# A change to a kernel

A Trainium2 kernel in raw Bass. Each change is traced through the code before it is run; then its result is given, and at the end why.

## The inputs

From the reference program:

~~~python
D_MODEL = 1024
BATCH = 1
SEQ = 2048
DEPTH = 1
D_MIX = D_MODEL
HG_HEADS = 4
HG_DK = 128
HG_DV = 128
HG_WIDTH = HG_HEADS * HG_DV
HG_CHUNK = 64
AT_HEADS = 8
AT_HEAD_DIM = 64
AT_WIDTH = AT_HEADS * AT_HEAD_DIM
DILATED_PATTERNS = ((128, 1), (512, 4), (2048, 16))
ATT_BLOCK = 128
ROPE_THETA = 10000.0
NORM_EPS = 1e-6
IN_SPLITS = (HG_HEADS * HG_DK, HG_HEADS * HG_DK, HG_WIDTH, HG_WIDTH,
             AT_WIDTH, AT_WIDTH, AT_WIDTH, AT_WIDTH)
IN_COLS = sum(IN_SPLITS)
kernel_name = "hgrn2_dilated_attn_parallel_hybrid"
_drawn_inputs = setup_inputs
def setup_inputs(seed: int = 0) -> dict:
    key = jax.random.key(seed)
    ks = jax.random.split(key, 8)
    x = jax.random.normal(ks[0], (BATCH, SEQ, D_MODEL), jnp.float32)
    norm_w = 1.0 + 0.02 * jax.random.normal(ks[1], (DEPTH, D_MODEL), jnp.float32)
    w_in = jax.random.normal(ks[2], (DEPTH, D_MODEL, IN_COLS), jnp.float32) * D_MODEL ** -0.5
    hgrn_lb_logits = 0.5 * jax.random.normal(ks[3], (DEPTH + 1, HG_HEADS * HG_DK), jnp.float32)
    hg_norm_w = 1.0 + 0.02 * jax.random.normal(ks[4], (DEPTH, HG_HEADS * HG_DV), jnp.float32)
    w_out = jax.random.normal(ks[5], (DEPTH, D_MIX, D_MODEL), jnp.float32) * D_MIX ** -0.5
    final_norm_w = 1.0 + 0.02 * jax.random.normal(ks[6], (D_MODEL,), jnp.float32)
    return {"x": x, "norm_w": norm_w, "w_in": w_in, "hgrn_lb_logits": hgrn_lb_logits,
            "hg_norm_w": hg_norm_w, "w_out": w_out, "final_norm_w": final_norm_w}
def setup_inputs(seed=0):
    import zlib
    import numpy as np
    out = dict(_drawn_inputs(seed))
    spreads = {}
    factors = {'norm_w': 4.613, 'hgrn_lb_logits': 2.71, 'hg_norm_w': 7.514, 'final_norm_w': 2.738}
    for name, (base, spread) in spreads.items():
        noise = np.random.default_rng([zlib.crc32(name.encode()), seed]).standard_normal(out[name].shape)
        drawn = base * np.exp(spread * noise) if base else spread * noise
        out[name] = __import__('jax').numpy.asarray(drawn.astype(out[name].dtype))
    for name, factor in factors.items():
        out[name] = (out[name] * factor).astype(out[name].dtype)
    return out
~~~

## The kernel

This version passes the check below. Parts that the changes do not touch are left out, as marked.

~~~python
from contextlib import ExitStack
import numpy as np
import concourse.bass as bass
from concourse import mybir
F32 = mybir.dt.float32
F32R = mybir.dt.float32r
I32 = mybir.dt.int32
ALU = mybir.AluOpType
ACT = mybir.ActivationFunctionType
P = 128
SEQ, D = 2048, 1024
KT_N = D // P
TILES = SEQ // P
HG_UNITS, AT_UNITS = 4, 4
UNITS = HG_UNITS + AT_UNITS
GC = 256
PIECES = 4
OUT_GROUPS = D // GC
X_SLOTS = 4
MX_SLOTS = 4
BLOCKS = 4
BT = SEQ // BLOCKS
CH = BT // P
HD = 64
EPS = 1e-6
PARTS = 3
LEVELS = 5
FILLS = 14
MASKED = -1e30
ONE = 1
HG_STEPS = ([("P", 0), ("K", 0), ("L", 0), ("P", 1)] + [("T", t) for t in range(5)]
# ... lines 32 to 35 left out
SPLIT_AT = {"prologue": (1, 4, 7, 10), "hgrn": (8, 10, 11, 13), "attention": (1, 4, 7, 10)}
def tiles_before(kind, b):
    return sum(k == "T" for k, _ in HG_STEPS[:HG_STEPS.index((kind, b))])
def odd_before(kind, b):
    return tiles_before(kind, b) // 2 * 2
def blocks_before(kind, tile):
    return sum(k == kind for k, _ in HG_STEPS[:HG_STEPS.index(("T", tile))])
# ... lines 43 to 85 left out
def build(nc, x, w_groups, norm_w, gate_g, lb_logits, final_w, rope, near_mask, far_mask, tri_masks, out):
    vg_dram = nc.dram_tensor("values_gates", (UNITS, SEQ, GC), F32, kind="Internal").ap()
    mixed_dram = nc.dram_tensor("mixed", (SEQ, D), F32, kind="Internal").ap()
    stat_dram = nc.dram_tensor("far_stats", (AT_UNITS, BLOCKS, BT * 4), F32, kind="Internal").ap()
    with ExitStack() as ctx:
        def sb(name, shape, dt=F32):
            return ctx.enter_context(nc.sbuf_tensor(name, shape, dt))
        def sem(name):
            return ctx.enter_context(nc.semaphore(name))
        bank = [ctx.enter_context(nc.psum_tensor(f"bank{i}", [P, 512], F32)) for i in range(8)]
# ... lines 96 to 102 left out
        sg_tile = [sb(f"sg_tile{s}", [P, P]) for s in range(2)]
        nw = sb("nw", [P, KT_N])
        ROOM = 14160
        room = sb("room", [P, ROOM])
        class Room:
            def __init__(self):
                self.at = 0
            def take(self, *shape):
                n = int(np.prod(shape))
                a = room[:, self.at:self.at + n]
                self.at += n
                assert self.at <= ROOM, self.at
                if len(shape) == 2:
                    a = a.rearrange("p (a b) -> p a b", a=shape[0])
                elif len(shape) == 3:
                    a = a.rearrange("p (a b c) -> p a b c", a=shape[0], b=shape[1])
                return a
# ... lines 120 to 180 left out
        def strip(half, k):
            return [half[:, k, s * D:(s + 1) * D] for s in range(2)]
# ... lines 183 to 192 left out
        lo_done, vz_ready, sig_done = sem("lo_done"), sem("vz_ready"), sem("sig_done")
        gate_done, gated, vg_stored0 = sem("gate_done"), sem("gated"), sem("vg_stored0")
# ... lines 195 to 202 left out
        passed_sp, passed_dve, passed_pool = sem("passed_sp"), sem("passed_dve"), sem("passed_pool")
# ... lines 204 to 227 left out
        fin_stored = [fin_stored0, fin_stored1]
        def dst_of(group_slot, part):
            return (wo_hi if part == 0 else wo_lo)[group_slot]
        def out_pieces(i, with_next):
            if with_next or not TILES - 7 <= i < TILES - 1:
                return []
            return [(2 * UNITS + 1 + z // PIECES, z % PIECES) for z in range(2 * (i - TILES + 7), 2 * (i - TILES + 8))]
        INTER = 8
        def qk_bank(i):
            return bank[7] if i in (1, 3) else bank[0]
        def vz_bank(t, beside):
            return {"prologue": (bank[7], bank[0]), "hgrn": (bank[7], bank[4]),
                    "attention": (bank[0] if t < INTER else bank[1], bank[0])}[beside][t % 2]
# ... lines 241 to 243 left out
        def _(sp):
            def after(semaphore, value):
                sp.wait_ge(semaphore, value)
                if not isinstance(value, int):
                    sp.sem_inc(passed_sp, 1)
            def load_piece(n, i):
                if not (isinstance(n, int) and 4 * n + i < 2):
                    after(lo_done, n * 4 + (i - 1))
                sp.dma_start(stage[i % 2][:, :, :],
                             w_groups[bass.ds(n, 1), :, 2 * i:2 * i + 2, :].rearrange("a p k c -> (a p) k c"))\
                    .then_inc(w_landed[i % 2], 16)
            def phase1_store(U, t):
                after(gated, U * 16 + (t + 1))
                sp.dma_start(vg_dram[bass.ds(U, 1), t * P:(t + 1) * P, :].rearrange("a t c -> (a t) c"),
                             vg_tile[t % 2][:, :]).then_inc(vg_stored[t % 2], 16)
# ... lines 259 to 263 left out
            def load_x(t):
                sp.dma_start(xt[t % X_SLOTS], x[t * P:(t + 1) * P, :]).then_inc(x_landed[t % X_SLOTS], 16)
# ... lines 266 to 286 left out
                def load_vg(b):
                    if b == 0:
                        after(vg_stored[0], u * 128 + 128)
                        after(vg_stored[1], u * 128 + 128)
                    after(out_stored[b % 2], u * 32 + (16 * (b // 2) + ONE))
                    src = vg_dram[bass.ds(u, 1), b * BT:(b + 1) * BT, :]
                    sp.dma_start(vg_blk[b % 2], src.rearrange("a (c t) n -> (a t) c n", c=CH))\
                        .then_inc(vg_loaded[b % 2], 16)
# ... lines 295 to 318 left out
            def load_mixed(t):
                sp.dma_start(mx[t % MX_SLOTS], mixed_dram[t * P:(t + 1) * P, :]).then_inc(mx_landed[t % MX_SLOTS], 16)
            def load_residual(t):
                sp.dma_start(xr[t % MX_SLOTS], x[t * P:(t + 1) * P, :]).then_inc(xr_landed[t % MX_SLOTS], 16)
            def attention(v, with_next):
                U = v + HG_UNITS
                T0 = v * TILES
                def load_near(g):
                    if g >= 2:
                        after(pv_mm, T0 + (4 * (g - 1) + 1 + ONE))
                    src = vg_dram[bass.ds(U, 1), g * BT:(g + 1) * BT, 0:P]
                    sp.dma_start(near_v[:, (4 * g) % 8:(4 * g) % 8 + 4, :],
                                 src.rearrange("a (c t) n -> (a t) c n", c=CH)).then_inc(nv_landed[g % 2], 16)
                def load_gate(g):
                    after(comb_stored, v * 64 + (16 * g + ONE))
                    src = vg_dram[bass.ds(U, 1), g * BT:(g + 1) * BT, P:GC]
                    sp.dma_start(gate, src.rearrange("a (c t) n -> (a t) c n", c=CH)).then_inc(gate_landed, 16)
# ... lines 336 to 406 left out
        def _(pe):
            def split_matmuls(dst, lhs_hi, lhs_lo, rhs_hi, rhs_lo, tiles=range(KT_N)):
                for k in tiles:
                    nc.tensor.matmul(dst, lhs_hi(k), rhs_hi(k), start=(k == 0), stop=False)
                    nc.tensor.matmul(dst, lhs_hi(k), rhs_lo(k), start=False, stop=False)
                    last = nc.tensor.matmul(dst, lhs_lo(k), rhs_hi(k), start=False, stop=(k == KT_N - 1))
                return last
            part_tiles = [range(0, 3), range(3, 6), range(6, KT_N)]
            def phase1_part(U, t, part):
                if part == 0:
                    if t == 0:
                        pe.wait_ge(lo_done, U * 8 + 4)
                        pe.wait_ge(roped_done, U * 16 - 16 * HG_UNITS)
                    elif t < INTER:
                        pe.wait_ge(sig_done, U * 16 + t)
                    elif t == INTER:
                        pe.wait_ge(s_taken, U * 64 - (64 * HG_UNITS - 4))
                    else:
                        pe.wait_ge(sig_done, U * 16 + (t - 1))
                sl = slice(t * P, (t + 1) * P)
                last = split_matmuls(vz_bank(t, "attention")[:, 0:GC],
                                     lambda k: u_hi[:, k, sl], lambda k: u_lo[:, k, sl],
                                     lambda k: w_hi[0][:, k, :], lambda k: w_lo[0][:, k, :], part_tiles[part])
                if part == PARTS - 1:
                    last.then_inc(vz_ready, 1)
            def phase1_tile(U, t, beside):
                if t == 0:
                    pe.wait_ge(lo_done, U * 8 + 4)
                if t >= 2:
                    pe.wait_ge(sig_done, U * 16 + (t - 1))
                if beside == "hgrn" and t % 2:
                    pe.wait_ge(kt_read, U * 4 + (blocks_before("M", t) - BLOCKS + ONE))
                sl = slice(t * P, (t + 1) * P)
                last = split_matmuls(vz_bank(t, beside)[:, 0:GC],
                                     lambda k: u_hi[:, k, sl], lambda k: u_lo[:, k, sl],
                                     lambda k: w_hi[0][:, k, :], lambda k: w_lo[0][:, k, :])
                last.then_inc(vz_ready, 1)
            pe.wait_ge(const_ready, 16 + 1)
            pe.sem_inc(lev_mm, LEVELS)
            def x_transposes(t):
                pe.wait_ge(xn_done, t + 1)
                if t >= 2:
                    pe.wait_ge(un_done, t - 1)
                for k in range(KT_N):
                    last = nc.tensor.transpose(bank[1 + 2 * (t % 2) + k // 4][:, (k % 4) * P:(k % 4 + 1) * P],
                                               xn[t % 2][:, k * P:(k + 1) * P], ident[:, :])
                last.then_inc(xT_done, 1)
# ... lines 454 to 461 left out
            with pe.Fori(0, HG_UNITS) as u:
                for kind, b in HG_STEPS:
                    if kind == "P":
                        if b == 0:
                            pe.wait_ge(lo_done, u * 8 + 8)
                            pe.wait_ge(sig_done, u * 16 + 16)
                        sl = slice(b * BT, (b + 1) * BT)
                        pe.wait_ge(q_read, u * 4 + (b + ONE))
# ... lines 470 to 475 left out
                    elif kind == "M":
                        pe.wait_ge(lev_ready, u * 4 + (b + 1 + ONE))
                        pe.wait_ge(kt_read, u * 4 + (b + ONE))
                        pe.wait_ge(sig_done, u * 16 + (16 + odd_before("M", b)))
                        for c in range(CH):
                            last = nc.tensor.transpose(bank[4][:, c * P:(c + 1) * P], kb[:, c * P:(c + 1) * P], ident[:, :])
# ... lines 482 to 516 left out
            def attention(v, with_next):
                U = v + HG_UNITS
                T0 = v * TILES
                for kind, i, part in attention_steps(with_next):
                    g, j = i // CH, i % CH
                    if kind == "X":
                        if i == 0 and part == 0:
                            pe.wait_ge(lo_done, U * 8 + 8)
                            pe.wait_ge(sig_done, U * 16 + 16)
                        elif part == 0 and i != 1:
                            pe.wait_ge(roped_done, T0 + (i if i >= 5 else i - 1))
                        sl = slice(i * P, (i + 1) * P)
                        last = split_matmuls(qk_bank(i)[:, 0:GC], lambda k: u_hi[:, k, sl], lambda k: u_lo[:, k, sl],
                                             lambda k: w_hi[1][:, k, :], lambda k: w_lo[1][:, k, :], part_tiles[part])
                        if part == PARTS - 1:
                            last.then_inc(qk_ready, 1)
                    elif kind == "Y":
# ... lines 534 to 598 left out
                        for f, src in enumerate((oT_near, oT_far)):
                            fill = v * (FILLS * 4) + (FILLS * g + 12 + f)
                            pe.wait_ge(pt_read, fill + 1)
                            for c in range(CH):
                                last = nc.tensor.transpose(bank[5 + f][:, c * P:(c + 1) * P], src[:, c * P:(c + 1) * P], ident[:, :])
                            last.then_inc(pt_mm, 1)
                    elif kind == "T":
                        phase1_part(U + 1, i, part)
            with pe.Fori(0, AT_UNITS - 1) as v:
                attention(v, True)
            attention(AT_UNITS - 1, False)
            pe.wait_ge(pt_read, FILLS * 4 * AT_UNITS + 2)
            pe.wait_ge(lo_done, 4 * (2 * UNITS + OUT_GROUPS))
            def mixed_transposes(t):
                pe.wait_ge(mx_landed[t % MX_SLOTS], 16 * (t // MX_SLOTS + 1))
                if t >= 2:
                    pe.wait_ge(mlo_done, t - 1)
                for k in range(KT_N):
                    last = nc.tensor.transpose(bank[1 + 2 * (t % 2) + k // 4][:, (k % 4) * P:(k % 4 + 1) * P],
                                               mx[t % MX_SLOTS][:, k * P:(k + 1) * P], ident[:, :])
                last.then_inc(mT_mm, 1)
            mixed_transposes(0)
            for t in range(TILES):
                if t + 1 < TILES:
                    mixed_transposes(t + 1)
                pe.wait_ge(mlo_done, t + 1)
                if t >= 2:
                    pe.wait_ge(hsum_done, t - 1)
                for n in range(OUT_GROUPS):
                    yb = (bank[5 + n // 2], (bank[7], bank[0])[n // 2])[t % 2]
                    last = split_matmuls(yb[:, (n % 2) * GC:(n % 2 + 1) * GC],
                                         lambda k: mT_hi[t % 2][:, k, :], lambda k: mT_lo[t % 2][:, k, :],
                                         lambda k: wo_hi[n][:, k, :], lambda k: wo_lo[n][:, k, :])
                last.then_inc(y_ready, 1)
        @block.scalar
        def _(act):
            def split_hi(n, i, slot):
                act.wait_ge(w_landed[i % 2], n * 32 + 16 * (i // 2 + 1))
                nc.scalar.copy(dst_of(slot, 0)[:, 2 * i:2 * i + 2, :], stage[i % 2][:, :, :]).then_inc(hi_done, 1)
            def phase1_tile(U, t, beside):
                vz = vz_bank(t, beside)
                act.wait_ge(vz_ready, U * 16 + (t + 1))
                if not (isinstance(U, int) and U == 0 and t < 2):
                    act.wait_ge(vg_stored[t % 2], U * 128 + 16 * (t // 2))
                nc.scalar.copy(vg_tile[t % 2][:, :], vz[:, 0:GC])
                nc.scalar.activation(sg_tile[t % 2][:, :], vz[:, P:GC], ACT.Sigmoid).then_inc(sig_done, 1)
                if t in SPLIT_AT[beside]:
                    if beside == "attention":
                        act.wait_ge(qk_ready, U * 16 - 16 * HG_UNITS)
                    elif beside == "hgrn":
                        act.wait_ge(f_ready, U * 4)
                    split_hi(2 * U + 1, SPLIT_AT[beside].index(t), 1)
            for step in range(TILES + 4):
                if step < TILES:
                    act.wait_ge(x_landed[step % X_SLOTS], 16 * (step // X_SLOTS + 1))
                    if step >= 1:
                        act.wait_ge(xsq_done, step)
                    nc.scalar.activation(xsq, xt[step % X_SLOTS], ACT.Square,
                                         accum_out=ss[:, step:step + 1]).then_inc(xsq_done, 1)
                t = step - 2
                if 0 <= t < TILES:
                    act.wait_ge(un_done, t + 1)
                    nc.scalar.copy(u_hi[:, :, t * P:(t + 1) * P], un[t % 2]).then_inc(uhi_done, 1)
                if step < 3:
                    for i in ((0,), (1, 2), (3,))[step]:
                        split_hi(0, i, 0)
                if step == 3:
                    act.wait_ge(lb_step, 2)
                    nc.scalar.activation(lb_in, lb_in, ACT.Exp).then_inc(lb_step, 1)
                if step >= 4:
                    phase1_tile(0, step - 4, "prologue")
            with act.Fori(0, HG_UNITS) as u:
                for kind, b in HG_STEPS:
                    if kind == "P":
                        if b == 0:
                            act.wait_ge(vz_ready, u * 16 + 16)
                            for i in (0, 1):
                                split_hi(2 * u + 2, i, 0)
                        act.wait_ge(q_ready, u * 4 + (b + 1))
                        act.wait_ge(q_read, u * 4 + (b + ONE))
                        nc.scalar.activation(sgq, bank[0][:, :], ACT.Sigmoid).then_inc(sq_done, 1)
                        if b == 0:
                            for i in (2, 3):
                                split_hi(2 * u + 2, i, 0)
                    elif kind == "K":
                        act.wait_ge(f_ready, u * 4 + (b + 1))
                        act.wait_ge(lev_ready, u * 4 + (b + ONE))
                        act.wait_ge(kt_mm, u * 4 + (b + ONE))
                        nc.scalar.activation(fb, bank[1][:, :], ACT.Sigmoid)
                        nc.scalar.activation(kb, bank[1][:, :], ACT.Sigmoid, scale=-1.0).then_inc(f_read, 1)
                    elif kind == "M":
                        act.wait_ge(kt_mm, u * 4 + (b + 1 + ONE))
# ... lines 691 to 702 left out
            def attention(v, with_next):
                U = v + HG_UNITS
                T0 = v * TILES
                for kind, i, part in attention_steps(with_next):
                    g, j = i // CH, i % CH
                    if kind == "Y":
                        act.wait_ge(yT_mm, T0 + (i + 1 + ONE))
                        if i == 0:
                            act.wait_ge(s_ready, T0 * 4 + ONE)
                        elif j == 0 and g >= 2:
                            act.wait_ge(s_ready, T0 * 4 + (16 * (g - 1) + ONE))
                        nc.scalar.activation(qT[g % 2][:, j * P:(j + 1) * P], bank[1][:, 0:P], ACT.Copy, scale=-(HD ** -0.5))
                        nc.scalar.copy(kT[:, i * P:(i + 1) * P], bank[1][:, P:2 * P]).then_inc(yT_read, 1)
                    elif kind in ("N", "R"):
                        lo = P if i == 0 else 0
                        for n in ((0, 1) if kind == "N" else (2, 3)):
                            h = n % 2
                            act.wait_ge(s_taken, T0 * 4 + (4 * i + n + 1 + 4))
                            buf = p_near[:, h, lo:] if n < 2 else p_far[:, h, 0:P * (g + 1)]
                            stt = (st_near if n < 2 else st_far)[g % 2]
                            nc.scalar.activation(buf, buf, ACT.Exp, scale=-1.0, bias=stt[:, j, h:h + 1],
                                                 accum_out=stt[:, j, 2 + h:3 + h]).then_inc(e_done, 1)
                        if kind == "R" and i in (0, 3, 6, 9):
                            act.wait_ge(vz_ready, U * 16 + 16)
                            split_hi(2 * U + 2, i // 3, 0)
                    elif kind in ("F", "H"):
                        fill = v * (FILLS * 4) + (FILLS * g + 3 * j)
                        for f in ((0,) if kind == "F" else (2,)):
                            act.wait_ge(pt_mm, fill + (f + 1 + ONE))
                            if f == 0:
                                act.wait_ge(pv_mm, T0 + i + ONE)
                            act.wait_ge(pt_read, fill + (f + 2))
                            fb_ = FILLS * g + 3 * j + f
                            if f == 0 and i == 0:
                                nc.scalar.copy(pT[0][:, 1, :], bank[5 + fb_ % 2][:, P:2 * P])
                                nc.scalar.copy(pT[0][:, 3, :], bank[5 + fb_ % 2][:, 3 * P:4 * P]).then_inc(pt_read, 1)
                            else:
                                n = 4 if f == 0 else g + 1
                                nc.scalar.copy(pT[f][:, 0:n, :].rearrange("p a b -> p (a b)"),
                                               bank[5 + fb_ % 2][:, 0:n * P]).then_inc(pt_read, 1)
                    elif kind == "W":
                        act.wait_ge(pv_mm, T0 + (i + 1 + ONE))
                        if j == 0:
                            act.wait_ge(pt_mm, v * (FILLS * 4) + FILLS * g + ONE)
                        nc.scalar.copy(oT_near[:, j * P:(j + 1) * P], bank[7][:, 0:P])
                        nc.scalar.copy(oT_far[:, j::4], bank[7][:, P:2 * P]).then_inc(oT_read, 1)
                        for n, q in out_pieces(i, with_next):
                            act.wait_ge(qk_ready, T0 + TILES)
                            split_hi(n, q, n - 2 * UNITS)
                    elif kind == "D":
                        g = i
                        act.wait_ge(dve_comb, v * 4 + (g + 1))
                        nc.scalar.activation(ea, ea, ACT.Exp)
                        nc.scalar.activation(eb, eb, ACT.Exp).then_inc(exp_comb, 1)
                    elif kind == "T" and part == PARTS - 1:
                        phase1_tile(U + 1, i, "attention")
            with act.Fori(0, AT_UNITS - 1) as v:
                attention(v, True)
            attention(AT_UNITS - 1, False)
            for t in range(TILES + 2):
                if t < TILES:
                    act.wait_ge(mT_mm, t + 1)
                    if t >= 2:
                        act.wait_ge(y_ready, t - 1)
                    for q in range(2):
                        last = nc.scalar.copy(mT_hi[t % 2][:, 4 * q:4 * q + 4, :].rearrange("p a b -> p (a b)"),
                                              bank[1 + 2 * (t % 2) + q][:, :])
                    last.then_inc(mhi_done, 1)
                if t >= 2:
                    act.wait_ge(hsum_done, t - 1)
                    if t >= 3:
                        act.wait_ge(hsq_done, t - 2)
                    nc.scalar.activation(hsq, hh[t % 2], ACT.Square, accum_out=ms_f[:, t - 2:t - 1]).then_inc(hsq_done, 1)
        @block.gpsimd
        def _(pool):
            def split_lo(n, i, slot):
                pool.wait_ge(hi_done, n * 4 + (i + 1))
                nc.gpsimd.tensor_tensor(dst_of(slot, 1)[:, 2 * i:2 * i + 2, :], stage[i % 2][:, :, :],
                                        dst_of(slot, 0)[:, 2 * i:2 * i + 2, :].bitcast(F32), ALU.subtract)\
                    .then_inc(lo_done, 1)
            def phase1_tile(U, t, beside):
                pool.wait_ge(sig_done, U * 16 + (t + 1))
                z = vg_tile[t % 2][:, P:GC]
                if beside == "attention":
                    nc.gpsimd.tensor_tensor(z, z, sg_tile[t % 2][:, :], ALU.mult).then_inc(gated, 1)
                else:
                    nc.gpsimd.tensor_tensor(z, z, sg_tile[t % 2][:, :], ALU.mult).then_inc(gate_done, 1)
                    pool.wait_ge(gate_done, U * 16 + (t + 1))
                    nc.gpsimd.tensor_tensor(z, z, g_cur, ALU.mult).then_inc(gated, 1)
                if t in SPLIT_AT[beside]:
                    split_lo(2 * U + 1, SPLIT_AT[beside].index(t), 1)
            nc.gpsimd.memset(ident[:, :], 0.0).then_inc(pool_step, 1)
            nc.gpsimd.memset(half_neg, -0.5).then_inc(pool_step, 1)
            pool.wait_ge(pool_step, 2)
            nc.gpsimd.affine_select(out=ident[:, :], in_=ident[:, :], compare_op=ALU.not_equal, fill=1.0,
                                    base=0, pattern=[[-1, P]], channel_multiplier=1).then_inc(const_ready, 1)
            own = 2
            for step in range(TILES + 4):
                if step < TILES:
                    pool.wait_ge(xsq_done, step + 1)
                    nc.gpsimd.tensor_scalar(ss[:, step:step + 1], ss[:, step:step + 1], 1.0 / D, EPS,
                                            ALU.mult, ALU.add).then_inc(pool_step, 1)
                    own += 1
                    pool.wait_ge(pool_step, own)
                    nc.gpsimd.tensor_tensor(rstd[:, step:step + 1], ss[:, step:step + 1], half_neg[:, 0:1],
                                            ALU.pow).then_inc(rstd_done, 1)
                if step < 3:
                    for i in ((0,), (1, 2), (3,))[step]:
                        split_lo(0, i, 0)
                if step == 3:
                    pool.wait_ge(g_landed, 16)
                    nc.gpsimd.tensor_copy(g_cur, g_all[:, 0, :]).then_inc(pool_step, 1)
                    own += 1
                if step >= 4:
                    phase1_tile(0, step - 4, "prologue")
            pool.wait_ge(lb_ready, 1)
            with pool.Fori(0, HG_UNITS) as u:
                for kind, b in HG_STEPS:
                    if kind == "P":
                        if b == 0:
                            pool.wait_ge(fk_ready, u * 4 + ONE)
                            pool.wait_ge(gated, u * 16 + 16)
                            nc.gpsimd.tensor_copy(lb, lb_all[:, bass.ds(u, 1)])
                            nc.gpsimd.tensor_copy(omlb, omlb_all[:, bass.ds(u, 1)])
                            nc.gpsimd.tensor_copy(g_cur, g_all[:, bass.ds(u + 1, 1), :].rearrange("p a b -> p (a b)"))\
                                .then_inc(cur_ready, 1)
                            pool.wait_ge(cur_ready, u + 1)
                            for i in range(PIECES):
                                split_lo(2 * u + 2, i, 0)
                    elif kind == "K":
                        pool.wait_ge(f_read, u * 4 + (b + 1 + ONE))
                        pool.sem_inc(passed_pool, 1)
                        nc.gpsimd.tensor_scalar(fb, fb, omlb[:, 0:1], lb[:, 0:1], ALU.mult, ALU.add)
                        nc.gpsimd.tensor_scalar(kb, kb, omlb[:, 0:1], None, ALU.mult).then_inc(fk_ready, 1)
                    elif kind == "O":
                        pool.wait_ge(osq_done, u * 4 + (b + 1 + ONE))
                        if b % 2 == 0:
                            pool.wait_ge(out_done1, u * 2 + (b // 2 + ONE))
                        else:
                            pool.wait_ge(out_done0, u * 2 + (b + 1) // 2 + ONE)
                        pool.sem_inc(passed_pool, 1)
                        nc.gpsimd.tensor_scalar(rs_o, ms_o, 1.0 / P, EPS, ALU.mult, ALU.add).then_inc(rs_half, 1)
                        pool.wait_ge(rs_half, u * 4 + (b + 1))
                        nc.gpsimd.tensor_tensor(rs_o, rs_o, half_neg[:, 0:CH], ALU.pow).then_inc(rs_done, 1)
                    elif kind == "T":
                        phase1_tile(u + 1, b, "hgrn")
            def attention(v, with_next):
                U = v + HG_UNITS
                for kind, i, part in attention_steps(with_next):
                    if kind == "R" and i in (0, 3, 6, 9):
                        split_lo(2 * U + 2, i // 3, 0)
                    elif kind == "W":
                        for n, q in out_pieces(i, with_next):
                            split_lo(n, q, n - 2 * UNITS)
                    elif kind == "T" and part == PARTS - 1:
                        phase1_tile(U + 1, i, "attention")
            with pool.Fori(0, AT_UNITS - 1) as v:
                attention(v, True)
            attention(AT_UNITS - 1, False)
            pool.wait_ge(comb_stored, AT_UNITS * 64 + ONE)
            nc.gpsimd.memset(o_half, -0.5).then_inc(pool_step, 1)
            own += 1
            for t in range(TILES):
                pool.wait_ge(hsq_done, t + 1)
                nc.gpsimd.tensor_scalar(ms_f[:, t:t + 1], ms_f[:, t:t + 1], 1.0 / D, EPS, ALU.mult, ALU.add).then_inc(pool_step, 1)
                own += 1
                pool.wait_ge(pool_step, own)
                nc.gpsimd.tensor_tensor(rs_f[:, t:t + 1], ms_f[:, t:t + 1], o_half, ALU.pow).then_inc(frs_done, 1)
        @block.vector
        def _(dve):
            count = [0]
            def tick(ins):
                count[0] += 1
                ins.then_inc(dve_step, 1)
                return count[0]
            def settle(upto=None):
                dve.wait_ge(dve_step, upto or count[0])
            def restart():
                settle()
                dve.sem_clear(dve_step)
                count[0] = 0
            def tt(dst, a_, b_, op=ALU.mult):
                return nc.vector.tensor_tensor(dst, a_, b_, op)
            dve.wait_ge(const_ready, 17)
            for step in range(TILES + 2):
                t = step - 1
                if 0 <= t < TILES:
# ... lines 890 to 892 left out
                    for q in range(2):
                        last = tt(un[t % 2][:, 4 * q:4 * q + 4, :],
                                  bank[1 + 2 * (t % 2) + q][:, :].rearrange("p (k t) -> p k t", k=4),
                                  nw[:, 4 * q:4 * q + 4, None].to_broadcast([P, 4, P]))
                    last.then_inc(un_done, 1)
                if step < TILES:
                    dve.wait_ge(rstd_done, step + 1)
                    if step >= 2:
                        dve.wait_ge(xT_done, step - 1)
                    nc.vector.tensor_scalar(xn[step % 2], xt[step % X_SLOTS], rstd[:, step:step + 1], None,
                                            ALU.mult).then_inc(xn_done, 1)
                t = step - 2
                if t >= 0:
# ... lines 906 to 908 left out
                if step == 2:
                    dve.wait_ge(lb_landed, 16)
                    nc.vector.tensor_tensor(lb_tmp, lb_in[:, 0, :], lb_in[:, 1, :], ALU.max).then_inc(lb_step, 1)
                    dve.wait_ge(lb_step, 1)
                    nc.vector.tensor_tensor(lb_in, lb_in, lb_tmp[:, None, :].to_broadcast([P, 2, HG_UNITS]),
                                            ALU.subtract).then_inc(lb_step, 1)
                if step == 5:
                    dve.wait_ge(lb_step, 3)
                    tick(tt(lb_tmp, lb_in[:, 0, :], lb_in[:, 1, :], ALU.add))
                    settle()
                    tick(nc.vector.reciprocal(lb_tmp, lb_tmp))
                    settle()
                    tick(tt(lb_all, lb_in[:, 0, :], lb_tmp))
                    settle()
                    tick(nc.vector.tensor_scalar(lb_all, lb_all, 1e-6, 1.0 - 1e-6, ALU.max, ALU.min))
                    settle()
                    nc.vector.tensor_scalar(omlb_all, lb_all, -1.0, 1.0, ALU.mult, ALU.add).then_inc(lb_ready, 1)
            dve.wait_ge(ulo_done, TILES)
            tick(nc.vector.memset(st, 0.0))
            tick(nc.vector.memset(Rb, 1.0))
            dve.wait_ge(tri_landed, 16)
            dve.sem_inc(lev_read, 2)
            def halves(ap, h):
                v_ = ap.rearrange("p (n s h) -> p n s h", s=2, h=h)
                return v_[:, :, 0, :], v_[:, :, 1, :]
            def bc(t_ap, side, h):
                v_ = t_ap.rearrange("p (n s) -> p n s", s=2)[:, :, side]
                return v_[:, :, None].to_broadcast([P, v_.shape[1], h])
            restart()
            with dve.Fori(0, HG_UNITS) as u:
                for kind, b in HG_STEPS:
# ... lines 940 to 1010 left out
                    elif kind == "M":
                        dve.wait_ge(o_mm, u * 4 + (b + ONE))
                        if b == 0:
                            tick(nc.vector.memset(states[0][:, 0, :], 0.0))
                        for l in range(LEVELS):
                            dve.wait_ge(lev_mm, u * 20 + (5 * b + l + 1 + LEVELS))
                            dve.wait_ge(lev_read, u * 20 + (5 * b + l + 2))
                            dve.sem_inc(passed_dve, 1)
                            settle()
                            src = bank[2 + l % 2][:, :].rearrange("p (c t) -> p c t", c=CH)
                            half = bank[2 + l % 2][:, 0:BT // 2].rearrange("p (c t) -> p c t", c=CH)
                            if l == 0:
                                last = nc.vector.copy_predicated(st, tri[:, l:l + 1, :].to_broadcast([P, CH, P]), src)
                            elif l < 3:
                                h = 4 << l
                                sel = tri[:, l:l + 1, 0:P // 2].to_broadcast([P, CH, P // 2])
                                into = st.rearrange("p c (n s h) -> p c n s h", s=2, h=h)[:, :, :, 1, :]
                                last = nc.vector.copy_predicated(into, sel.rearrange("p c (n h) -> p c n h", h=h),
                                                                 half.rearrange("p c (n h) -> p c n h", h=h))
                            elif l == 3:
                                tick(nc.vector.tensor_copy(st[0:32, :, 32:64], half[0:32, :, 0:32]))
                                last = nc.vector.tensor_copy(st[64:96, :, 96:128], half[64:96, :, 32:64])
                            else:
                                last = nc.vector.tensor_copy(st[0:64, :, 64:128], src[0:64, :, 64:128])
                            last.then_inc(lev_read, 1)
                        dve.wait_ge(u_mm, u * 4 + (b + 1 + ONE))
                        for c in range(CH):
                            if b == BLOCKS - 1 and c == CH - 1:
                                continue
                            settle()
                            nxt = states[b % 2][:, c + 1, :] if c < CH - 1 else states[(b + 1) % 2][:, 0, :]
                            tick(nc.vector.scalar_tensor_tensor(out=nxt, in0=states[b % 2][:, c, :],
                                                                scalar=tot[128][:, c:c + 1],
                                                                in1=bank[5][:, c * P:(c + 1) * P],
                                                                op0=ALU.mult, op1=ALU.add))
                        dve.wait_ge(lev_read, u * 20 + (5 * b + LEVELS + 2))
                        settle()
                        dve.sem_inc(st_ready, 1)
                    elif kind == "Z":
                        dve.wait_ge(rs_done, u * 4 + (b + 1 + ONE))
                        for c in range(CH):
                            last = (nc.vector.scalar_tensor_tensor(
                                out=vg_blk[b % 2][:, c, P:GC], in0=bank[6][:, c * P:(c + 1) * P],
                                scalar=rs_o[:, c:c + 1], in1=vg_blk[b % 2][:, c, P:GC], op0=ALU.mult, op1=ALU.mult))
                        last.then_inc((out_done0, out_done1)[b % 2], 1)
                restart()
            dve.sem_inc(s_taken, 4)
            dve.sem_inc(pt_read, 2)
            dve.wait_ge(rope_landed, 16)
            def attention(v, with_next):
                U = v + HG_UNITS
                T0 = v * TILES
                for kind, i, part in attention_steps(with_next):
                    g, j = i // CH, i % CH
                    if kind == "X" and part == PARTS - 1:
                        dve.wait_ge(qk_ready, T0 + (i + 1))
                        if i >= 2:
                            dve.wait_ge(yT_mm, T0 + (i - 1 + ONE))
                        else:
                            dve.wait_ge(yT_mm, T0 + ONE)
                        x4 = qk_bank(i)[:, 0:GC].rearrange("p (n h c) -> p n h c", n=4, h=2)
                        r4 = roped[i % 2].rearrange("p n (h c) -> p n h c", h=2)
                        m4 = rtmp.rearrange("p n (h c) -> p n h c", h=2)
# ... lines 1074 to 1080 left out
                        tick(tt(r4[:, :, 0, :], r4[:, :, 0, :], m4[:, :, 0, :], ALU.subtract))
                        tick(tt(r4[:, :, 1, :], r4[:, :, 1, :], m4[:, :, 1, :], ALU.add))
                        settle()
                        dve.sem_inc(roped_done, 1)
                    elif kind in ("N", "R"):
                        lo = P if i == 0 else 0
                        for n in ((0, 1) if kind == "N" else (2, 3)):
                            h = n % 2
                            dve.wait_ge(s_ready, T0 * 4 + (4 * i + n + 1 + ONE))
                            if n != 1:
                                before = FILLS * ((i - 1) // 4) + 3 * ((i - 1) % 4) + max(n, 1) if i else 0
                                dve.wait_ge(pt_mm, v * (FILLS * 4) + (before + ONE))
                            if n == 0 and j == 0 and g < 2:
                                dve.wait_ge(stat_stored, v * 64 + ONE)
                            if n == 0 and j == 0 and g >= 2:
                                dve.wait_ge(stat_stored, v * 64 + (16 * (g - 1) + ONE))
                            if n < 2:
# ... lines 1098 to 1101 left out
                            if i == 0:
                                dve.wait_ge(tab_landed, 32)
                            dve.sem_inc(passed_dve, 1)
                            settle()
                            nc.vector.tensor_tensor_reduce(out=dst, in0=src, in1=msk, scale=1.0, scalar=3e38,
                                                           op0=ALU.add, op1=ALU.min, accum_out=stt[:, j, h:h + 1])\
                                .then_inc(s_taken, 1)
                    elif kind == "B":
# ... lines 1110 to 1113 left out
                        dve.wait_ge(pt_read, fill + 3)
                        nc.vector.tensor_copy(pT[1][:, 0:g + 1, :].rearrange("p a b -> p (a b)"),
                                              bank[5 + fb_ % 2][:, 0:P * (g + 1)]).then_inc(pt_read, 1)
                    elif kind == "D":
                        g = i
                        near, far = st_near[g % 2], st_farn[g % 2]
                        dve.wait_ge(stat_landed[g % 2], v * 32 + 16 * (g // 2 + 1))
                        settle()
                        tick(tt(top, near[:, :, 0:2], far[:, :, 0:2], ALU.min))
                        settle()
                        tick(tt(ea, top, near[:, :, 0:2], ALU.subtract))
                        tick(tt(eb, top, far[:, :, 0:2], ALU.subtract))
                        settle()
                        dve.sem_inc(dve_comb, 1)
                    elif kind == "E":
                        g = i
                        near, far = st_near[g % 2], st_farn[g % 2]
                        dve.wait_ge(exp_comb, v * 4 + (g + 1))
                        tick(tt(den, ea, near[:, :, 2:4]))
                        tick(tt(tsum, eb, far[:, :, 2:4]))
                        settle()
                        tick(tt(den, den, tsum, ALU.add))
                        settle()
                        tick(nc.vector.reciprocal(rden, den))
                        settle()
                        tick(tt(wa, ea, rden))
                        tick(tt(wb, eb, rden))
                    elif kind == "C":
                        g = i
                        fill = v * (FILLS * 4) + (FILLS * g + 12)
                        settle()
                        dve.wait_ge(pt_mm, fill + 1 + ONE)
                        dve.wait_ge(pt_read, fill + 2)
                        c4 = comb.rearrange("p c (h d) -> p (c h) d", h=2)
                        def v8(ap):
                            return ap.rearrange("p (n d) -> p n d", d=HD)
                        def w8(ap):
                            return ap.rearrange("p c h -> p (c h)")[:, :, None].to_broadcast([P, 2 * CH, HD])
                        dve.wait_ge(comb_done, v * 4 + (g + ONE))
                        tt(c4, v8(bank[5][:, :]), w8(wa)).then_inc(pt_read, 1)
                        dve.wait_ge(pt_mm, fill + 2 + ONE)
                        tick(tt(v8(bank[6][:, :]), v8(bank[6][:, :]), w8(wb)))
                        settle()
                        dve.wait_ge(pt_read, fill + 3)
                        tt(c4, v8(bank[6][:, :]), c4, ALU.add).then_inc(pt_read, 1)
                        dve.wait_ge(gate_landed, v * 64 + 16 * (g + 1))
                        dve.wait_ge(pt_read, fill + 4)
                        tt(gate, gate, comb).then_inc(comb_done, 1)
                restart()
            with dve.Fori(0, AT_UNITS - 1) as v:
                attention(v, True)
            attention(AT_UNITS - 1, False)
            for t in range(TILES + 2):
                if t < TILES:
                    dve.wait_ge(mhi_done, t + 1)
                    for q in range(2):
                        last = tt(mT_lo[t % 2][:, 4 * q:4 * q + 4, :].rearrange("p a b -> p (a b)"),
                                  bank[1 + 2 * (t % 2) + q][:, :],
                                  mT_hi[t % 2][:, 4 * q:4 * q + 4, :].rearrange("p a b -> p (a b)").bitcast(F32), ALU.subtract)
                    last.then_inc(mlo_done, 1)
                if t >= 1 and t - 1 < TILES:
                    z = t - 1
                    dve.wait_ge(y_ready, z + 1)
                    dve.wait_ge(xr_landed[z % MX_SLOTS], 16 * (z // MX_SLOTS + 1))
                    if z >= 2:
                        dve.wait_ge(fin_stored[z % 2], 16 * (z // 2))
                    for q in range(2):
                        yb = (bank[5 + q], (bank[7], bank[0])[q])[z % 2]
                        last = tt(hh[z % 2][:, 512 * q:512 * q + 512], yb[:, :], xr[z % MX_SLOTS][:, 512 * q:512 * q + 512], ALU.add)
                    last.then_inc(hsum_done, 1)
                if t >= 2:
                    z = t - 2
                    dve.wait_ge(frs_done, z + 1)
                    if z == 0:
                        dve.wait_ge(tab_landed, 48)
                    nc.vector.scalar_tensor_tensor(out=hh[z % 2], in0=hh[z % 2], scalar=rs_f[:, z:z + 1], in1=fw,
                                                   op0=ALU.mult, op1=ALU.mult).then_inc(fin_done, 1)
def constants():
    half = HD // 2
    inv = (np.float32(1.0) / np.power(np.float32(10000.0), np.arange(half, dtype=np.float32) / np.float32(half))).astype(np.float32)
    ang = (np.arange(SEQ, dtype=np.float32)[:, None] * inv[None, :]).astype(np.float32)
    rope = np.stack([np.cos(ang), np.sin(ang)], 1).astype(np.float32).reshape(TILES, P, 2, half)
    rope = np.ascontiguousarray(rope.transpose(1, 0, 2, 3))
    qi = np.arange(P)[:, None]
    dist = qi + P - np.arange(2 * P)[None, :]
    near = np.where((dist >= 0) & (dist <= 128), 0.0, -MASKED).astype(np.float32)
    step = qi + (CH - 1) * P - np.arange(BT)[None, :]
    times = ((step >= 0) & (step <= 128)).astype(np.int64) + ((step >= 0) & (step % 4 == 0))
    far = np.where(times > 0, -np.log(np.maximum(times, 1)), -MASKED).astype(np.float32)
    si, ti = np.arange(P)[:, None], np.arange(P)[None, :]
    tri = [(si // 8 == ti // 8) & (si <= ti)]
    for h in (8, 16):
        pairs = (si // (2 * h) == ti // (2 * h)) & (si // h < ti // h)
        later = pairs.reshape(P, P // (2 * h), 2, h)[:, :, 1, :].reshape(P, P // 2)
        tri.append(np.concatenate([later, np.zeros_like(later)], 1))
    return rope, near, far, np.ascontiguousarray(np.stack(tri, 1).astype(np.int32))
def kernel(x, norm_w, w_in, hgrn_lb_logits, hg_norm_w, w_out, final_norm_w):
    import concourse.bacc as bacc
    from concourse.bass_utils import run_bass_kernel_spmd
    def tiles_of(w):
        return w.reshape(KT_N, P, GC).transpose(1, 0, 2)
    w = np.asarray(w_in)[0].reshape(D, 8, 4, P)
    groups = []
    for U in range(UNITS):
# ... lines 1218 to 1221 left out
    for n in range(OUT_GROUPS):
        groups.append(tiles_of(wo[:, n * GC:(n + 1) * GC]))
    g = np.asarray(hg_norm_w)[0].reshape(HG_UNITS, P)
    g = np.concatenate([g, np.ones((1, P), np.float32)], 0)
    rope, near, far, tri = constants()
    arrays = {
        "x": np.asarray(x)[0],
        "w_groups": np.stack(groups),
        "norm_w": np.asarray(norm_w)[0].reshape(KT_N, P).T,
        "gate_g": np.broadcast_to(g[None], (P, HG_UNITS + 1, P)),
        "lb_logits": np.asarray(hgrn_lb_logits).reshape(2, HG_UNITS, P).transpose(2, 0, 1),
        "final_w": np.broadcast_to(np.asarray(final_norm_w)[None], (P, D)),
        "rope": rope, "near_mask": near, "far_mask": far, "tri_masks": tri,
    }
    arrays = {f"in_{k}": np.ascontiguousarray(a) for k, a in arrays.items()}
    nc = bacc.Bacc("TRN2", target_bir_lowering=False, num_devices=1, dynamic_dma_scratch_size=1024)
    args = [nc.dram_tensor(k, a.shape, mybir.dt.from_np(a.dtype), kind="ExternalInput").ap() for k, a in arrays.items()]
    out = nc.dram_tensor("out_0", (SEQ, D), F32, kind="ExternalOutput").ap()
# ... lines 1240 to 1243 left out
~~~

## The check

Each version is built for the chip and then run in the instruction-level simulator with its race detector on. The run must end, and the outputs must be finite and agree with the reference within bounds. A version can fail by a data race, a semaphore race, a deadlock, NaN or inf, wrong values, a read of memory that it has not written, or a refusal by the build. The simulator fills memory that was never written with NaN and refuses most reads of bytes that still belong to an earlier tile.

## Change 1, to the kernel above

~~~diff
--- before.py
+++ after.py
@@ -641,7 +641,10 @@
                 if not (isinstance(U, int) and U == 0 and t < 2):
                     act.wait_ge(vg_stored[t % 2], U * 128 + 16 * (t // 2))
                 nc.scalar.copy(vg_tile[t % 2][:, :], vz[:, 0:GC])
-                nc.scalar.activation(sg_tile[t % 2][:, :], vz[:, P:GC], ACT.Sigmoid).then_inc(sig_done, 1)
+                if beside == "attention":
+                    nc.scalar.activation(sg_tile[t % 2][:, :], vz[:, P:GC], ACT.Exp, scale=-1.0).then_inc(sig_done, 1)
+                else:
+                    nc.scalar.activation(sg_tile[t % 2][:, :], vz[:, P:GC], ACT.Sigmoid).then_inc(sig_done, 1)
                 if t in SPLIT_AT[beside]:
                     if beside == "attention":
                         act.wait_ge(qk_ready, U * 16 - 16 * HG_UNITS)
@@ -784,7 +787,9 @@
                 pool.wait_ge(sig_done, U * 16 + (t + 1))
                 z = vg_tile[t % 2][:, P:GC]
                 if beside == "attention":
-                    nc.gpsimd.tensor_tensor(z, z, sg_tile[t % 2][:, :], ALU.mult).then_inc(gated, 1)
+                    nc.gpsimd.tensor_scalar(sg_tile[t % 2][:, :], sg_tile[t % 2][:, :], 1.0, None, ALU.add).then_inc(gate_done, 1)
+                    pool.wait_ge(gate_done, U * 16 + (t + 1))
+                    nc.gpsimd.tensor_tensor(z, z, sg_tile[t % 2][:, :], ALU.divide).then_inc(gated, 1)
                 else:
                     nc.gpsimd.tensor_tensor(z, z, sg_tile[t % 2][:, :], ALU.mult).then_inc(gate_done, 1)
                     pool.wait_ge(gate_done, U * 16 + (t + 1))
~~~

### Trace

1. Hunk one (scalar engine, `phase1_tile`): for `beside == "attention"` the second activation into `sg_tile[t % 2]` becomes `Exp` with `scale=-1.0`, reading the same `vz[:, P:GC]` and still giving `sig_done` +1. Hunk two (Pool, `phase1_tile`): in the same branch the single multiply becomes a `tensor_scalar` add of 1.0 in place on `sg_tile[t % 2]` with `gate_done` +1, a wait for `gate_done` at `U * 16 + (t + 1)`, and a divide of `z` with `gated` +1.

2. Formula. The old value was z * sigmoid(z). The new one is z / (1 + exp(-z)), which is algebraically the same. `nc.scalar.copy(vg_tile[t % 2][:, :], vz[:, 0:GC])` still puts z in columns P:GC, so numerator and exponent come from the same bank columns. Divide order: in0 is `z` and in1 is `sg_tile`, hence z over (1 + e).

3. Does `gate_done` match its new target? The increments printed are one per tile. The prologue calls U = 0, t = 0..15, giving 16. The hgrn loop calls `phase1_tile(u + 1, b, "hgrn")` for u = 0..3, hence U = 1..4, bringing it to 80. Attention calls `phase1_tile(U + 1, i, "attention")` with U = v + 4. At v = 0 the argument is 5, t = 0 waits for 5*16+1 = 81, and its own increment takes 80 to 81. At t = 7 the target is 88, and at t = 15 it is 96. At v = 1, t = 8 the target is 6*16+9 = 105. At v = 2, t = 15 it is 7*16+16 = 128. `attention_steps` is left out, but `sig_done` and `gated` already use this same numbering over 16 tiles. The final call has `with_next` False; the unit argument would be 8, and PE's closing needs show only eight units of values. Each target equals the exact running count.

4. Could another increment satisfy that wait early? Among printed lines only Pool touches `gate_done`. Each increment is followed by its wait before the next tile, so at most one is outstanding. The 81st can come only from the new add.

5. Pool neighbours. The add reads `sg_tile` after `pool.wait_ge(sig_done, U * 16 + (t + 1))`, and that signal sits on the activation that writes it. ScalarE's queue is strict FIFO; the copy before it is covered as the multiply's read of z was. The divide reads bytes the add wrote. Pool order alone is no barrier between cores, by the Trainium skill's GPSIMD page, and the completion wait on `gate_done` stands between the two.

6. Can ScalarE overwrite `sg_tile[t % 2]` while Pool still uses it? For tile t + 2 it waits for `vg_stored[t % 2]`. At U = 5, t = 2 the target is 5*128+16 = 656. That store was issued by SP after `after(gated, U * 16 + (t + 1))`, with `gated` now on the divide's completion, and the divide came after the add completed. For t = 0 of a new unit the target is U*128, meaning all eight stores of that parity in each earlier unit. This chain covers the added write too.

7. PSUM. The new `Exp` reads the bank that `Sigmoid` read, under `act.wait_ge(vz_ready, ...)`, and signals `sig_done` when done. PE's `phase1_part` waits still rest on that signal. Pool touches only SBUF.

8. Overflow? z comes from rows of unit rms times `norm_w` near 4.6, through weights of standard deviation 1/32, so its standard deviation is about 4.6. The extreme is around 25, where exp(25) is about 7e10, far below the fp32 limit near exp(88). Adding 1 keeps the denominator at least 1, so no division by zero. For large negative z the quotient goes to a tiny finite number, as z * sigmoid(z) does.

9. Precision. The ScalarE page gives exp a budget of 400 ULP, measured 165, about 2e-5 relative; the softmax already uses `Exp`. On a gate factor this is small, though the bounds are not printed.

10. Legality. Operands are fp32 `[128, 128]` SBUF tiles. `tensor_scalar` with a None second scalar already appears on Pool for `kb`. `ALU.divide` on Pool is new; `ALU.pow` in `tensor_tensor` is already accepted there. The Trainium skill does not say whether divide is allowed on that engine, so a small doubt remains.

11. Progress. The new wait depends only on the preceding Pool instruction, so no cycle arises.

12. Weighing: no certain or possible fault was found. The riskiest new access is the divide's read of `sg_tile` right after the in-place add, closed by `pool.wait_ge(gate_done, U * 16 + (t + 1))`. The forecast is a pass, with the legality of divide as the remaining risk.

Verdict before the run: it passes the check (chance of passing: 86 in 100).

### Result

The version was refused by the build.

~~~text
AssertionError: tensor_tensor on nc.gpsimd: divide with in0 dt.float32, in1 dt.float32 and out dt.float32 has no Pool-engine datapath: with a floating-point out the Pool engine runs only pow, or add, subtract and mult on floating-point inputs (neuron-cc: NCC_IBIR766 "the Pool engine only supports pow/add/subtract/mult for float TensorTensor", or NCC_IXCG966 / NCC_IXCG083 when in0 is a 32- or 64-bit integer); use nc.vector.tensor_tensor
  line 779, in build: @block.gpsimd
  line 865, in _: attention(v, True)
  line 863, in attention: phase1_tile(U + 1, i, "attention")
  line 792, in phase1_tile: nc.gpsimd.tensor_tensor(z, z, sg_tile[t % 2][:, :], ALU.divide).then_inc(gated, 1)
~~~

## Trying a fix

Step 10 of the trace left this open: the message refuses `ALU.divide` in `nc.gpsimd.tensor_tensor` on three `dt.float32` operands and admits only pow, add, subtract and mult. A repair must form the quotient from those: `sg_tile` to the power -1, then `ALU.mult`. It is the only Pool divide printed.

~~~diff
--- before.py
+++ after.py
@@ -789,6 +789,9 @@
                 if beside == "attention":
                     nc.gpsimd.tensor_scalar(sg_tile[t % 2][:, :], sg_tile[t % 2][:, :], 1.0, None, ALU.add).then_inc(gate_done, 1)
-                    pool.wait_ge(gate_done, U * 16 + (t + 1))
-                    nc.gpsimd.tensor_tensor(z, z, sg_tile[t % 2][:, :], ALU.divide).then_inc(gated, 1)
+                    pool.wait_ge(gate_done, U * 32 + (2 * t + 1 - 16 * (HG_UNITS + 1)))
+                    nc.gpsimd.tensor_tensor(sg_tile[t % 2][:, :], sg_tile[t % 2][:, :],
+                                            nw[:, 0:1].to_broadcast([P, P]), ALU.pow).then_inc(gate_done, 1)
+                    pool.wait_ge(gate_done, U * 32 + (2 * t + 2 - 16 * (HG_UNITS + 1)))
+                    nc.gpsimd.tensor_tensor(z, z, sg_tile[t % 2][:, :], ALU.mult).then_inc(gated, 1)
                 else:
                     nc.gpsimd.tensor_tensor(z, z, sg_tile[t % 2][:, :], ALU.mult).then_inc(gate_done, 1)
@@ -862,4 +865,7 @@
                     elif kind == "T" and part == PARTS - 1:
                         phase1_tile(U + 1, i, "attention")
+            nc.gpsimd.memset(nw[:, 0:1], -1.0).then_inc(pool_step, 1)
+            own += 1
+            pool.wait_ge(pool_step, own)
             with pool.Fori(0, AT_UNITS - 1) as v:
                 attention(v, True)
~~~

Both new operations are in the message's list. `gate_done` stands at 80 before attention and now rises by two per tile: unit 5, tile 0 waits for 81 and 82, unit 7, tile 15 for 175 and 176. `nw` is last read for `un`, before `un_done` 16, which ScalarE has waited for before later `sig_done` values release Pool. Risks are a left-out use of `nw` and the broadcast operand on Pool; both look small. Chance of passing: 85 in 100.

The patched version passed the check.

The pass confirms that the build accepts pow and mult here, with the broadcast exponent, and that the doubled `gate_done` counts hold in the simulator; the patched version was not run on a chip. It cures the fault for the check and keeps `Exp` and the quotient. Beside change 1 it adds one Pool instruction and one wait per attention tile, and it overwrites column 0 of `nw`, which then no longer holds norm weights. The try's sentence that a repair must form the quotient from the Pool's list was too strict: the kernel already takes reciprocals on `nc.vector`. That no left-out line still needs `nw` was a guess.

## Why change 1 failed

The rule that decides the case comes from the message: with a floating-point output, a Pool `tensor_tensor` has only pow, or add, subtract and mult on floating-point inputs. Before the change the attention branch used `ALU.mult`, which is on that list. No semaphore or count plays a part, and the builder asserted on the divide after it had traced the `tensor_scalar` add two lines before.

On a chip. The build refuses this version, so no program exists and nothing reaches a chip.

The trace in hindsight. Step 10 reached the deciding line and left it open: "`ALU.divide` on Pool is new; `ALU.pow` in `tensor_tensor` is already accepted there." Acceptance of pow says nothing about divide. Step 12's forecast of a pass was false, and it named the divide's read of `sg_tile` as the riskiest new access, while the fault lay in the operation itself. The printed Pool code was a warning: its `tensor_tensor` calls use only `ALU.subtract`, `ALU.mult` and `ALU.pow`, and every printed reciprocal is on `nc.vector`. That pattern suggests the limit without proving it.

Step 3 left the last attention call open. With `with_next` False, `v` is `AT_UNITS - 1`, so `U + 1` is 8, beyond the units 0 to 7; whether T steps occur there rests on `attention_steps`, which is not printed. Its counts 81, 88, 96, 105 and 128 are right for the changed version, with one `gate_done` increment per tile. The patched version raises it twice per attention tile, so its counts differ. The failing version was never run, so the steps on synchronisation and range were not tested on it; the patched version passed with the same `Exp` and the same add.

To carry over. When a change puts an ALU operation on GpSimd that the kernel does not already use there in that instruction form, check it against the engine's own list: a floating-point Pool `tensor_tensor` takes pow, or add, subtract and mult on floating-point inputs, and not divide.
